# Re-pipelining of the per-block scale, round and residual-split steps after the normalisations, over the Vector, Scalar and GpSimd streams

A Trainium2 kernel in raw Bass, reviewed for correctness before it was run.

## The reference

~~~python
import math
import jax, jax.numpy as jnp
from jax import lax
import numpy as np
D_MODEL = 2048
BATCH = 1
SEQ = 256
DEPTH = 1
N_Q_HEADS = 32
N_KV_HEADS = 4
GROUP = N_Q_HEADS // N_KV_HEADS
HEAD_DIM = 64
ATTN_WIDTH = N_Q_HEADS * HEAD_DIM
KV_WIDTH = N_KV_HEADS * HEAD_DIM
WINDOW = 128
BLOCK = 128
NEG_INF = -1e30
N_BUCKETS = 32
MAX_DISTANCE = 128
LRU_WIDTH = D_MODEL
LRU_BLOCKS = 16
LRU_BLOCK_W = LRU_WIDTH // LRU_BLOCKS
CONV_WIDTH = 4
LRU_C = 8.0
D_FF = 4 * D_MODEL
EPS = 1e-6
IN_SPLITS = (LRU_WIDTH, LRU_WIDTH, ATTN_WIDTH, KV_WIDTH, KV_WIDTH, D_MODEL, D_MODEL)
IN_WIDTH = sum(IN_SPLITS)
def _rms_norm(x, g):
    xf = x.astype(jnp.float32)
    y = xf * lax.rsqrt(jnp.mean(xf * xf, axis=-1, keepdims=True) + EPS)
    return (y * g.astype(jnp.float32)).astype(x.dtype)
def _modulate(h, shift, scale):
    return h * (1.0 + scale[:, None, :]) + shift[:, None, :]
def _causal_depthwise_conv(x, w, b):
    s = x.shape[1]
    xp = jnp.pad(x, ((0, 0), (CONV_WIDTH - 1, 0), (0, 0)))
    y = b
    for k in range(CONV_WIDTH):
        y = y + xp[:, k:k + s] * w[k]
    return y
def _rg_lru(x, wa, ba, wx, bx, lam):
    b_, s, w = x.shape
    xb = x.reshape(b_, s, LRU_BLOCKS, LRU_BLOCK_W)
    r = jax.nn.sigmoid(jnp.einsum("bshi,hij->bshj", xb, wa).reshape(b_, s, w) + ba)
    i = jax.nn.sigmoid(jnp.einsum("bshi,hij->bshj", xb, wx).reshape(b_, s, w) + bx)
    log_a = -LRU_C * r.astype(jnp.float32) * jax.nn.softplus(-lam.astype(jnp.float32))
    a = jnp.exp(log_a)
    mult = jnp.sqrt(-jnp.expm1(2.0 * log_a))
    mult = jnp.where(jnp.arange(s)[None, :, None] == 0, 1.0, mult)
    u = mult * (i * x).astype(jnp.float32)
    def step(h, au):
        a_t, u_t = au
        h = a_t * h + u_t
        return h, h
    h0 = jnp.zeros((b_, w), jnp.float32)
    _, hs = lax.scan(step, h0, (jnp.swapaxes(a, 0, 1), jnp.swapaxes(u, 0, 1)))
    return jnp.swapaxes(hs, 0, 1).astype(x.dtype)
def _t5_causal_bucket(rel):
    max_exact = N_BUCKETS // 2
    relf = jnp.maximum(rel, 1).astype(jnp.float32)
    large = max_exact + (jnp.log(relf / max_exact) / math.log(MAX_DISTANCE / max_exact)
                         * (N_BUCKETS - max_exact)).astype(jnp.int32)
    large = jnp.minimum(large, N_BUCKETS - 1)
    return jnp.where(rel < max_exact, rel, large)
def _band_bias_and_mask(rel_bias, n_blocks):
    qi = jnp.arange(BLOCK)[:, None]
    ki = jnp.arange(2 * BLOCK)[None, :]
    rel = qi + BLOCK - ki
    bucket = _t5_causal_bucket(jnp.maximum(rel, 0))
    bias = jnp.transpose(rel_bias[bucket], (2, 0, 1)).astype(jnp.float32)
    bias = bias.reshape(N_KV_HEADS, GROUP, BLOCK, 2 * BLOCK)
    kpos = jnp.arange(n_blocks)[:, None, None] * BLOCK - BLOCK + ki[None]
    valid = (kpos >= 0) & (rel[None] >= 0) & (rel[None] < WINDOW)
    return bias, valid
def _swa_sink_attention(q, k, v, sinks, rel_bias):
    b_, s, _ = q.shape
    n = s // BLOCK
    bias, valid = _band_bias_and_mask(rel_bias, n)
    q = q.reshape(b_, n, BLOCK, N_KV_HEADS, GROUP, HEAD_DIM)
    def band(t):
        t = t.reshape(b_, s, N_KV_HEADS, HEAD_DIM)
        tp = jnp.pad(t, ((0, 0), (BLOCK, 0), (0, 0), (0, 0)))
        tp = tp.reshape(b_, n + 1, BLOCK, N_KV_HEADS, HEAD_DIM)
        return jnp.concatenate([tp[:, :-1], tp[:, 1:]], axis=2)
    kb, vb = band(k), band(v)
    logits = jnp.einsum("bnqkgd,bnskd->bnkgqs", q, kb,
                        preferred_element_type=jnp.float32) * (HEAD_DIM ** -0.5)
    logits = jnp.where(valid[None, :, None, None], logits + bias[None, None], NEG_INF)
    sink = sinks.astype(jnp.float32).reshape(N_KV_HEADS, GROUP)[None, None, :, :, None, None]
    m = jnp.maximum(jnp.max(logits, axis=-1, keepdims=True), sink)
    e = jnp.exp(logits - m)
    p = e / (jnp.sum(e, axis=-1, keepdims=True) + jnp.exp(sink - m))
    o = jnp.einsum("bnkgqs,bnskd->bnqkgd", p.astype(vb.dtype), vb)
    return o.reshape(b_, s, ATTN_WIDTH)
def first_inputs(seed: int = 0) -> dict:
    key = jax.random.key(seed)
    ks = jax.random.split(key, 24)
    f32 = jnp.float32
    L, D = DEPTH, D_MODEL
    def nrm(k, shape, scale):
        return jax.random.normal(k, shape, f32) * scale
    a_c = jax.random.uniform(ks[12], (L, LRU_WIDTH), f32, 0.9, 0.999)
    a0 = a_c ** (1.0 / LRU_C)
    lam = jnp.log(a0) - jnp.log1p(-a0)
    return {
        "x": nrm(ks[0], (BATCH, SEQ, D), 1.0),
        "c": nrm(ks[1], (BATCH, D), 1.0),
        "w_ada": nrm(ks[2], (L, D, 6 * D), 0.5 * D ** -0.5),
        "b_ada": nrm(ks[3], (L, 6 * D), 0.02),
        "norm1_g": 1.0 + nrm(ks[4], (L, D), 0.02),
        "w_in": nrm(ks[5], (L, D, IN_WIDTH), D ** -0.5),
        "conv_w": nrm(ks[6], (L, CONV_WIDTH, LRU_WIDTH), CONV_WIDTH ** -0.5),
        "conv_b": nrm(ks[7], (L, LRU_WIDTH), 0.02),
        "lru_wa": nrm(ks[8], (L, LRU_BLOCKS, LRU_BLOCK_W, LRU_BLOCK_W), LRU_BLOCK_W ** -0.5),
        "lru_ba": nrm(ks[9], (L, LRU_WIDTH), 0.02),
        "lru_wx": nrm(ks[10], (L, LRU_BLOCKS, LRU_BLOCK_W, LRU_BLOCK_W), LRU_BLOCK_W ** -0.5),
        "lru_bx": nrm(ks[11], (L, LRU_WIDTH), 0.02),
        "lru_lambda": lam,
        "w_lru_out": nrm(ks[13], (L, LRU_WIDTH, D), LRU_WIDTH ** -0.5),
        "w_attn_out": nrm(ks[14], (L, ATTN_WIDTH, D), ATTN_WIDTH ** -0.5),
        "attn_sinks": nrm(ks[15], (L, N_Q_HEADS), 1.0),
        "rel_bias": nrm(ks[16], (N_BUCKETS, N_Q_HEADS), 0.5),
        "w_out": nrm(ks[17], (L, D, D), D ** -0.5),
        "norm2_g": 1.0 + nrm(ks[18], (L, D), 0.02),
        "w_ff1": nrm(ks[19], (L, D, D_FF), D ** -0.5),
        "w_ff2": nrm(ks[20], (L, D_FF, D), D_FF ** -0.5),
        "final_g": 1.0 + nrm(ks[21], (D,), 0.02),
    }
def first_block(x, c, w_ada, b_ada, norm1_g, w_in, conv_w, conv_b, lru_wa, lru_ba, lru_wx,
              lru_bx, lru_lambda, w_lru_out, w_attn_out, attn_sinks, rel_bias, w_out,
              norm2_g, w_ff1, w_ff2, final_g):
    split_idx = list(np.cumsum(IN_SPLITS)[:-1])
    c_act = jax.nn.silu(c)
    for l in range(DEPTH):
        mod = jnp.dot(c_act, w_ada[l]) + b_ada[l]
        shift1, scale1, gate1, shift2, scale2, gate2 = jnp.split(mod, 6, axis=-1)
        h = _modulate(_rms_norm(x, norm1_g[l]), shift1, scale1)
        proj = jnp.einsum("bsd,de->bse", h, w_in[l])
        lru_x, lru_gate, q, k, v, g_a, g_b = jnp.split(proj, split_idx, axis=-1)
        xc = _causal_depthwise_conv(lru_x, conv_w[l], conv_b[l])
        rec = _rg_lru(xc, lru_wa[l], lru_ba[l], lru_wx[l], lru_bx[l], lru_lambda[l])
        y_a = jnp.einsum("bsw,wd->bsd", rec * jax.nn.gelu(lru_gate, approximate=True),
                         w_lru_out[l])
        att = _swa_sink_attention(q, k, v, attn_sinks[l], rel_bias)
        y_b = jnp.einsum("bsw,wd->bsd", att, w_attn_out[l])
        merged = jax.nn.sigmoid(g_a) * y_a + jax.nn.sigmoid(g_b) * y_b
        x = x + gate1[:, None, :] * jnp.einsum("bsd,de->bse", merged, w_out[l])
        h2 = _modulate(_rms_norm(x, norm2_g[l]), shift2, scale2)
        ff = jnp.square(jax.nn.relu(jnp.einsum("bsd,df->bsf", h2, w_ff1[l])))
        x = x + gate2[:, None, :] * jnp.einsum("bsf,fd->bsd", ff, w_ff2[l])
    return _rms_norm(x, final_g)
DEPTH_2 = 2
HEAD_DIM_2 = 128
H_FOX = 6
H_DSA = 6
H_MEM = 4
D_FOX = H_FOX * HEAD_DIM_2
D_DSA = H_DSA * HEAD_DIM_2
D_MEMG = H_MEM * HEAD_DIM_2
D_MIX = D_FOX + D_DSA + D_MEMG
IDX_HEADS = 16
IDX_DIM = 64
INDEX_TOPK = 256
N_MEM = 256
Q_BLOCK = 128
ROPE_THETA = 10000.0
LN_EPS = 1e-5
ALPHA = (2 * DEPTH_2) ** 0.25
BETA = (8 * DEPTH_2) ** -0.25
NEG = -1e30
SPLITS = (
    D_FOX, D_FOX, D_FOX, D_FOX, H_FOX,
    D_DSA, D_DSA, D_DSA, D_DSA,
    IDX_HEADS * IDX_DIM, IDX_DIM, IDX_HEADS,
    D_MEMG, D_MEMG,
)
N_IN = sum(SPLITS)
def rope(x, pos):
    d = x.shape[-1]
    half = d // 2
    inv_freq = ROPE_THETA ** (-jnp.arange(half, dtype=jnp.float32) / half)
    ang = pos.astype(jnp.float32)[:, None] * inv_freq[None, :]
    cos = jnp.cos(ang)[None, :, None, :].astype(x.dtype)
    sin = jnp.sin(ang)[None, :, None, :].astype(x.dtype)
    x1, x2 = x[..., :half], x[..., half:]
    return jnp.concatenate([x1 * cos - x2 * sin, x2 * cos + x1 * sin], axis=-1)
def to_blocks(a):
    b, s = a.shape[0], a.shape[1]
    return jnp.moveaxis(a.reshape(b, s // Q_BLOCK, Q_BLOCK, *a.shape[2:]), 1, 0)
def from_blocks(a):
    a = jnp.moveaxis(a, 0, 1)
    return a.reshape(a.shape[0], a.shape[1] * a.shape[2], *a.shape[3:])
def fox_attention(q, k, v, cum_logf):
    b, s, h, d = q.shape
    scale = d ** -0.5
    key_pos = jnp.arange(s)
    c_keys = jnp.transpose(cum_logf, (0, 2, 1))
    q_pos = key_pos.reshape(s // Q_BLOCK, Q_BLOCK)
    def one_block(args):
        qb, cb, tb = args
        sc = jnp.einsum('bqhd,bkhd->bhqk', qb, k).astype(jnp.float32) * scale
        sc = sc + (jnp.transpose(cb, (0, 2, 1))[:, :, :, None] - c_keys[:, :, None, :])
        causal = tb[:, None] >= key_pos[None, :]
        sc = jnp.where(causal[None, None], sc, NEG)
        p = jax.nn.softmax(sc, axis=-1).astype(v.dtype)
        return jnp.einsum('bhqk,bkhd->bqhd', p, v)
    out = lax.map(one_block, (to_blocks(q), to_blocks(cum_logf), q_pos))
    return from_blocks(out)
def dsa_attention(q, k, v, q_idx, k_idx, w_idx):
    b, s, h, d = q.shape
    topk = min(INDEX_TOPK, s // 4)
    scale = d ** -0.5
    idx_scale = IDX_DIM ** -0.5
    key_pos = jnp.arange(s)
    q_pos = key_pos.reshape(s // Q_BLOCK, Q_BLOCK)
    def one_block(args):
        qb, qib, wb, tb = args
        rel = jax.nn.relu(jnp.einsum('bqhi,bki->bqhk', qib, k_idx).astype(jnp.float32) * idx_scale)
        score = jnp.einsum('bqhk,bqh->bqk', rel, wb.astype(jnp.float32))
        causal = tb[:, None] >= key_pos[None, :]
        score = jnp.where(causal[None], score, NEG)
        _, sel = lax.top_k(score, topk)
        valid = sel <= tb[None, :, None]
        kg = jax.vmap(lambda kk, ii: kk[ii])(k, sel)
        vg = jax.vmap(lambda vv, ii: vv[ii])(v, sel)
        sc = jnp.einsum('bqhd,bqkhd->bhqk', qb, kg).astype(jnp.float32) * scale
        sc = jnp.where(jnp.transpose(valid, (0, 1, 2))[:, None], sc, NEG)
        p = jax.nn.softmax(sc, axis=-1).astype(vg.dtype)
        return jnp.einsum('bhqk,bqkhd->bqhd', p, vg)
    out = lax.map(one_block, (to_blocks(q), to_blocks(q_idx), to_blocks(w_idx), q_pos))
    return from_blocks(out)
def memory_attention(q, k_mem, v_mem):
    scale = q.shape[-1] ** -0.5
    sc = jnp.einsum('bshd,bmhd->bhsm', q, k_mem).astype(jnp.float32) * scale
    p = jax.nn.softmax(sc, axis=-1).astype(v_mem.dtype)
    return jnp.einsum('bhsm,bmhd->bshd', p, v_mem)
def layer_norm(z, g, b):
    zf = z.astype(jnp.float32)
    mu = jnp.mean(zf, axis=-1, keepdims=True)
    var = jnp.mean(jnp.square(zf - mu), axis=-1, keepdims=True)
    out = (zf - mu) * lax.rsqrt(var + LN_EPS) * g.astype(jnp.float32) + b.astype(jnp.float32)
    return out.astype(z.dtype)
def hybrid_layer(x, mem, w_in, b_forget, w_mem_kv, w_out, ln_gain, ln_bias):
    b, s, _ = x.shape
    pos = jnp.arange(s)
    h = jnp.einsum('bsd,dn->bsn', x, w_in)
    offsets = np.cumsum(SPLITS)[:-1].tolist()
    (fq, fk, fv, fg, f_logit,
     dq, dk, dv, dg,
     iq, ik, iw,
     mq, mg) = jnp.split(h, offsets, axis=-1)
    heads = lambda t, nh: t.reshape(b, s, nh, HEAD_DIM_2)
    log_f = jax.nn.log_sigmoid(f_logit.astype(jnp.float32) + b_forget.astype(jnp.float32))
    cum_logf = jnp.cumsum(log_f, axis=1)
    y_fox = fox_attention(heads(fq, H_FOX), heads(fk, H_FOX), heads(fv, H_FOX), cum_logf)
    y_fox = y_fox.reshape(b, s, D_FOX) * jax.nn.silu(fg)
    q_idx = rope(iq.reshape(b, s, IDX_HEADS, IDX_DIM), pos)
    k_idx = rope(ik.reshape(b, s, 1, IDX_DIM), pos)[:, :, 0, :]
    w_idx = iw * (IDX_HEADS ** -0.5)
    y_dsa = dsa_attention(rope(heads(dq, H_DSA), pos), rope(heads(dk, H_DSA), pos), heads(dv, H_DSA),
                          q_idx, k_idx, w_idx)
    y_dsa = y_dsa.reshape(b, s, D_DSA) * jax.nn.silu(dg)
    kv = jnp.einsum('bmd,dn->bmn', mem, w_mem_kv)
    k_mem, v_mem = jnp.split(kv, 2, axis=-1)
    m = mem.shape[1]
    y_mem = memory_attention(heads(mq, H_MEM), k_mem.reshape(b, m, H_MEM, HEAD_DIM_2),
                             v_mem.reshape(b, m, H_MEM, HEAD_DIM_2))
    y_mem = y_mem.reshape(b, s, D_MEMG) * jax.nn.silu(mg)
    y = jnp.concatenate([y_fox, y_dsa, y_mem], axis=-1)
    y = jnp.einsum('bsn,nd->bsd', y, w_out)
    return layer_norm(ALPHA * x + y, ln_gain, ln_bias)
def second_inputs(seed: int = 0) -> dict:
    key = jax.random.key(seed)
    ks = jax.random.split(key, 8)
    x = jax.random.normal(ks[0], (BATCH, SEQ, D_MODEL), jnp.float32)
    mem = jax.random.normal(ks[1], (BATCH, N_MEM, D_MODEL), jnp.float32)
    w_in = jax.random.normal(ks[2], (DEPTH_2, D_MODEL, N_IN), jnp.float32) * D_MODEL ** -0.5
    b_forget = 3.0 + 0.5 * jax.random.normal(ks[3], (DEPTH_2, H_FOX), jnp.float32)
    w_mem_kv = jax.random.normal(ks[4], (DEPTH_2, D_MODEL, 2 * D_MEMG), jnp.float32) * D_MODEL ** -0.5
    w_out = jax.random.normal(ks[5], (DEPTH_2, D_MIX, D_MODEL), jnp.float32) * (D_MIX ** -0.5) * BETA
    ln_gain = 1.0 + 0.05 * jax.random.normal(ks[6], (DEPTH_2, D_MODEL), jnp.float32)
    ln_bias = 0.02 * jax.random.normal(ks[7], (DEPTH_2, D_MODEL), jnp.float32)
    return {"x": x, "mem": mem, "w_in": w_in, "b_forget": b_forget, "w_mem_kv": w_mem_kv,
            "w_out": w_out, "ln_gain": ln_gain, "ln_bias": ln_bias}
def second_block(x, mem, w_in, b_forget, w_mem_kv, w_out, ln_gain, ln_bias):
    h = x
    for l in range(DEPTH_2):
        h = hybrid_layer(h, mem, w_in[l], b_forget[l], w_mem_kv[l], w_out[l], ln_gain[l], ln_bias[l])
    return h
def setup_inputs(seed=0):
    out = dict(first_inputs(seed))
    for name, value in second_inputs(seed + 1).items():
        if name != "x":
            out[name + "_2"] = value
    return out
def reference(
    x, c, w_ada, b_ada, norm1_g, w_in, conv_w, conv_b, lru_wa, lru_ba, lru_wx, lru_bx,
    lru_lambda, w_lru_out, w_attn_out, attn_sinks, rel_bias, w_out, norm2_g, w_ff1, w_ff2,
    final_g, mem_2, w_in_2, b_forget_2, w_mem_kv_2, w_out_2, ln_gain_2, ln_bias_2,
):
    x = first_block(
        x, c, w_ada, b_ada, norm1_g, w_in, conv_w, conv_b, lru_wa, lru_ba, lru_wx, lru_bx,
        lru_lambda, w_lru_out, w_attn_out, attn_sinks, rel_bias, w_out, norm2_g, w_ff1, w_ff2,
        final_g,
    )
    return second_block(
        x, mem_2, w_in_2, b_forget_2, w_mem_kv_2, w_out_2, ln_gain_2, ln_bias_2,
    )
_drawn_inputs = setup_inputs
def setup_inputs(seed=0):
    import zlib
    import numpy as np
    out = dict(_drawn_inputs(seed))
    spreads = {}
    factors = {'norm1_g': 8.0,
     'conv_b': 5.41,
     'lru_wa': 2.68,
     'lru_ba': 8.0,
     'lru_bx': 8.0,
     'attn_sinks': 8.0,
     'rel_bias': 3.42,
     'norm2_g': 5.761,
     'final_g': 2.689,
     'mem_2': 3.666,
     'b_forget_2': 40.752,
     'w_mem_kv_2': 3.523}
    for name, (base, spread) in spreads.items():
        noise = np.random.default_rng([zlib.crc32(name.encode()), seed]).standard_normal(out[name].shape)
        drawn = base * np.exp(spread * noise) if base else spread * noise
        out[name] = __import__('jax').numpy.asarray(drawn.astype(out[name].dtype))
    for name, factor in factors.items():
        out[name] = (out[name] * factor).astype(out[name].dtype)
    return out
~~~

## The kernel before

This version passed the check below.

Parts that the change does not touch are left out, as marked.

~~~python
import math
from collections import namedtuple
from contextlib import ExitStack
from dataclasses import dataclass, field
import numpy as np
import concourse.bass as bass
from concourse import mybir
F32 = mybir.dt.float32
F32R = mybir.dt.float32r
ALU = mybir.AluOpType
ACT = mybir.ActivationFunctionType
AX = mybir.AxisListType
D = 2048
S = 256
NB = D // 128
EPS = 1e-6
LN_EPS = 1e-5
ALPHA = 4 ** 0.25
NEG = -1e30
TAKEN = -3e38
SC1 = 64 ** -0.5
SC2 = 128 ** -0.5
# ... lines 23 to 25 left out
V_LNG, V_LNB, V_C, V_ADA, V_SINK, V_BF = 176, 208, 240, 256, 352, 384
V_END = 396
C_ONE, C_ID, C_DUP, C_SWAP, C_U = 0, 128, 256, 384, 512
C_COS128, C_SIN128, C_COS64, C_SIN64, C_END = 768, 1024, 1280, 1536, 1792
CH = 1024
NRAW = 10
NSP = 4
AHEAD = NSP - 1
PERM = [(b, 8 + b) if b < 8 else (8 + b, 16 + b) for b in range(16)]
# ... lines 35 to 292 left out
def mirrored(ap):
    a = [list(z) for z in ap.ap]
    step, n = a[-1]
    return bass.AP(tensor=ap.tensor, offset=ap.offset + step * (n - 1), ap=a[:-1] + [[-step, n]])
def v32(ap):
    return ap.bitcast(F32)
def pair(t, j):
# ... lines 300 to 303 left out
def _build(nc, ctx, d_x, d_mem, d_vec, d_cst, d_hot, d_relb, d_ada, d_lru, d_w, d_s2, d_out):
# ... lines 305 to 315 left out
    RES = at("RES", [128, NB, S], place(NB * S * 4))
    o_h = place(2 * NB * S * 4)
    Hhi, Hlo = at("Hhi", [128, NB, S], o_h, F32R), at("Hlo", [128, NB, S], o_h + 16384, F32R)
    o_a = place(4 * 16384)
    o_acc = place(4096)
# ... lines 321 to 328 left out
    TG = at("TG", [128, 4, 512], place(4 * 2048))
# ... lines 330 to 336 left out
    LP = at("LP", [128, 3, 2, S], o_lp)
    PT = at("PT", [128, 2, 4, 128], o_pt)
    BT = at("BT", [128, 2, 2, S], o_bt)
    SM = at("SM", [128, 4, 6, 2], o_sm)
    MX8 = at("MX8", [128, 2, 8], o_sm + 192)
    CS, SPH = at("CS", [128, NB], o_sm + 256), at("SPH", [128, NB], o_sm + 320)
    LPS = at("LPS", [128, 8, 16], o_lp)
    LW = [at(f"LW{c}", [128, CH], o_lp + 4096 * c if c < 3 else o_kv + 4096) for c in range(4)]
    hot, relb, gsb = at("hot", [32, 384], o_kv), at("relb", [32, 32], o_kv + 1536), at("gsb", [32, 384], o_kv + 2048)
    sumS, sumT = (LP[:, i, :, :].rearrange("p a s -> p (a s)") for i in range(2))
    Rv, R2, R3, R4 = (BT[:, i // 2, i % 2, :] for i in range(4))
    Rq = LP[:, 2, 0, :]
    acc = [at("acc0", [128, CH], o_acc), at("acc1", [128, CH], o_a)]
    KM, VM = at("KM", [128, 4, S], o_kv), at("VM", [128, 2, 512], o_kv + 4096)
    KT, VT = at("KT", [128, 2, S], o_kv), at("VT", [128, 2, 256], o_kv + 2048)
    XR = at("XR", [128, NB, S], o_a + 32768)
    AT, XC, AA, MM = (at(n, [128, NB, S], o_a + 16384 * i) for i, n in enumerate(("AT", "XC", "AA", "MM")))
    Zh, Zl = at("Zh", [128, NB, S], o_a + 16384, F32R), at("Zl", [128, NB, S], o_a + 32768, F32R)
    TB = at("TB", [128, NB, S], o_a + 16384)
    Gh, Gl = at("Gh", [128, NB, S], o_a, F32R), at("Gl", [128, NB, S], o_a + 32768, F32R)
    MH = [at("Mh0", [128, NB, S], o_a + 16384, F32R), at("Mh1", [128, NB, S], o_a + 16384, F32R)]
    ML = [at("Ml0", [128, NB, S], o_a + 49152, F32R), at("Ml1", [128, NB, S], o_a + 32768, F32R)]
    Fh = [at(f"Fh{i}", [128, 8, S], o_a + 32768 * i, F32R) for i in range(2)]
    Fl = [at(f"Fl{i}", [128, 8, S], o_a + 32768 * i + 8192, F32R) for i in range(2)]
    DQ, DK, DV = at("DQ", [128, 6, S], o_a), at("DK", [128, 6, S], o_a + 6144), at("DV", [128, 2, 768], o_a + 12288)
    FQ, FK, FV = (at("FQ", [128, 6, S], o_a + 18432), at("FK", [128, 6, S], o_a + 24576),
                  at("FV", [128, 2, 768], o_a + 30720))
    MQ, IQ = at("MQ", [128, 4, S], o_a + 36864), at("IQ", [128, 8, S], o_a + 40960)
    Y = at("Y", [128, NB, S], o_a + 49152)
    Yh, Yl = at("Yh", [128, NB, S], o_a + 49152, F32R), at("Yl", [128, NB, S], o_a, F32R)
    IK, SC = at("IK", [128, S], o_acc), at("SC", [128, 384], o_acc + 1024)
    TK, LF = at("TK", [128, 2, 22], o_acc + 2560), at("LF", [128, 2, 6], o_acc + 2752)
    CQ, SMALL = at("CQ", [128, 2, 6], o_acc + 2816), at("SMALL", [128, 6, 16], o_acc + 2880)
    bank = [nc.alloc_psum_tensor(f"bank{i}", [128, 512], F32) for i in range(3)]
    pS2 = nc.alloc_psum_tensor("pS2", [128, 2, 512], F32)
    pS = pS2[:, 0, :]
    pT, pO, pM = (nc.alloc_psum_tensor(f"p{i}", [128, 512], F32) for i in "TOM")
    banks = [bank[0], bank[1], bank[2], pS, pS2[:, 1, :], pO, pT]
    gdram = nc.dram_tensor("gtab", (32, 384), F32, kind="Internal").ap()
    def v(c, n=1):
        return vec[:, c:c + n]
    def tslot(b):
        return TG[:, 2 + (b // 2) % 2, (b % 2) * 256:(b % 2) * 256 + 256]
    def sem(name):
        return ctx.enter_context(nc.semaphore(f"s_{name}"))
# ... lines 382 to 393 left out
    s_mup, s_mu, s_sh, s_zc, s_zs, s_totz, s_td, s_cen, s_cenp = (
        sem(n) for n in ("mup", "mu", "sh", "zc", "zs", "totz", "td", "cen", "cenp"))
    s_xr, s_sl, s_slp, s_hh, s_h, s_hp = (sem(n) for n in ("xr", "sl", "slp", "hh", "h", "hp"))
    s_a1 = sem("a1")
    s_sp, s_gt, s_gsb, s_gms, s_pre, s_lg, s_lt, s_ls, s_lm, s_lu, s_la, s_sr, s_scan = (
# ... lines 399 to 428 left out
    FOLD = {g: n for n, g in enumerate((2, 0, 3, 1, 4, 5, 6, 7, 8, 9, 10, 11))}
# ... lines 430 to 438 left out
    for i, first in enumerate((0, 16, 20, 36, 52)):
        tensors[f"H{i + 1}"] = (Hhi, Hlo)
        ready[f"H{i + 1}"] = lambda kt, i=i, first=first: (s_h, first + (kt // 4 if i == 1 else kt) + 1)
    for i in range(2):
        tensors[f"M{i}"] = (MH[i], ML[i])
# ... lines 444 to 459 left out
    def job_heads(job, l):
        nk = 256 if job.kind == "mem" else 128 * (job.t + 1)
        Q, K, V = {"mem": (MQ, KM, VM), "dsa": (DQ, DK, DV), "fox": (FQ, FK, FV)}[job.kind]
# ... lines 463 to 485 left out
    for l in range(2):
        for name, dst, half, n0, count in (("iq", IQ, 32, 0, 4), ("dq", DQ, 64, 4, 3), ("dk", DK, 64, 7, 3)):
            for j in range(count):
                turned += 16 * (128 // half)
                ropes[name, count * l + j] = (dst, j, half, 10 * l + n0 + j, turned, l)
    plain = {"mq": (MQ, 2), "fq": (FQ, 3), "fk": (FK, 3)}
    by_token = {"dv": (DV, 3), "fv": (FV, 3)}
# ... lines 493 to 499 left out
    def sync(sp):
# ... lines 501 to 505 left out
        for b in range(1, NB, 2):
            sp.wait_ge(s_hh, 64 + b + 1)
            sp.dma_start(d_out[:, b - 1:b + 1, :], RES[:, b - 1:b + 1, :]).then_inc(s_out, 16)
        sp.wait_ge(s_out, 8 * 16)
    def tensor(pe):
# ... lines 511 to 683 left out
        def total_mean(l):
            yield from ticks(1)
            clear("T")
            for src, sem_, count in ((sumT, s_zs, 6 * (l + 1)), (pair(RES, 7), s_sh, 8 * (l + 1))):
                pe.wait_ge(sem_, count)
                for h in range(2):
# ... lines 690 to 693 left out
        def first_mean(l):
# ... lines 695 to 697 left out
            for n in range(4):
                ins = pe.matmul(pS[:, 0:256], ones, RES[:, n, :], start=(n == 0), stop=(n == 3), skip_group_check=True)
            ins.then_inc(s_mup, 1)
            held["S"] = (s_mu, l + 1)
# ... lines 702 to 779 left out
    def scalar(act):
# ... lines 781 to 805 left out
        def norm1(half):
            act.wait_ge(s_a1, half + 1)
            act.wait_ge(s_mod, FOLD[half] + 1)
            for b in range(8 * half, 8 * half + 8):
                act.wait_ge(s_xr, b // 2 + 1)
                act.activation(Hhi[:, b, :], XR[:, b, :], ACT.Identity, scale=A1v[:, b:b + 1],
                               bias=mod[:, b:b + 1]).then_inc(s_hh, 1)
        def gates(j, n):
            yield from ticks(n)
            if j == 0:
# ... lines 816 to 818 left out
                act.wait_ge(s_sp, 2)
                act.wait_ge(s_h, 16)
            for g, bk in ((0, pS), (1, pT)):
                act.wait_ge(s_lg, 2 * j + g + 1)
# ... lines 823 to 852 left out
        def weigh(a, jn, nk):
            L = LP[:, jn % 3, :, 0:nk]
# ... lines 855 to 884 left out
                        act.wait_ge(s_ixq, 16 * l + job.n + 1)
                        act.wait_ge(*lp_user[job.jn - 3])
                        act.activation(LP[:, job.jn % 3, :, 0:nk], pS2[:, :, 0:nk], ACT.Relu, scale=0.125).then_inc(s_ixr, 1)
                    elif job.a >= 0 and step == 2:
                        turned_out(job.a, job_heads(job, l)[0])
                    elif job.a >= 0 and step == 3:
                        b, q = Y0[job.kind] + 2 * job.b, slice(job.t * 128, job.t * 128 + 128)
                        act.wait_ge(s_pv, job.a + 1)
                        act.activation(Y[:, b:b + 2, q], pO[:, 0:256].rearrange("p (a q) -> p a q", a=2), ACT.Copy).then_inc(s_o, 1)
                yield
                for job, step in flight(l, advance):
                    if job.a >= 0 and step == 1:
                        weigh(job.a, job.jn, job_heads(job, l)[0])
                    elif job.a >= 0 and step == 0:
                        exps(job.a, job.jn, job_heads(job, l)[0], False)
                yield
        def gate(j):
            g0, g1, g2 = TG[:, 0, :], TG[:, 1, :], TG[:, 2, :]
            act.wait_ge(s_gb, j + 1)
            if j:
                act.wait_ge(s_ge, j)
            act.activation(g1, g0, ACT.Tanh).then_inc(s_gt2, 1)
            yield
            act.wait_ge(s_ge, j + 1)
            if j == 0:
                act.wait_ge(s_scan, NB)
            act.activation(pair(Zh, j), g2, ACT.Copy).then_inc(s_gf, 1)
        def att_split():
            for q in range(4):
                act.wait_ge(s_mm, sigb7.chunks[q] + 1)
                act.wait_ge(s_o, 32)
                act.activation(Hhi[:, 4 * q:4 * q + 4, :], AT[:, 4 * q:4 * q + 4, :], ACT.Copy).then_inc(s_ath, 1)
                yield
        def merged(j):
            act.wait_ge(s_yb, j + 1)
            if j == 0:
                act.wait_ge(s_h, 20)
            act.activation(pair(Gh, j), TG[:, 1, :], ACT.Copy, scale=0.5).then_inc(s_gh, 1)
            yield
        def squares(n, j, sem_, count):
            act.wait_ge(sem_, count)
            if j == 0:
                act.wait_ge(s_tr, (32, 32, 48, 64)[n])
                if n:
                    act.wait_ge(s_tot, n)
                act.activation(sumS, pair(RES, 0), ACT.Square).then_inc(s_sq, 1)
                return
            if j == 1:
                act.wait_ge(*((s_gl, 8), (s_f, 32), (s_y, 8), (s_y, 16))[n])
            if j >= 3:
                act.wait_ge(s_ss, 6 * n + j - 2)
            act.activation(TG[:, j % 2, :], pair(RES, j), ACT.Square).then_inc(s_sq, 1)
        def blocks(n, kind):
            for q in range(8):
                yield
                for b in (2 * q, 2 * q + 1):
                    act.wait_ge(s_sl, 16 * n + b + 1)
                    if kind == "mod":
                        ins = act.activation(Hhi[:, b, :], tslot(b), ACT.Identity, bias=mod[:, 48 + b:49 + b])
                    elif kind == "rms":
                        ins = act.activation(Hhi[:, b, :], RES[:, b, :], ACT.Copy)
                    elif kind == "ln":
                        ins = act.activation(Hhi[:, b, :], tslot(b), ACT.Identity, bias=v(V_LNB + b))
                    ins.then_inc(s_hh, 1)
        def norm(n):
            yield
            yield from ticks((0, 0, 4, 0)[n])
            act.wait_ge(s_inv, n + 2)
            act.activation(Rq if n == 3 else R4, R3, ACT.Sqrt).then_inc(s_root, 1)
            if n == 3:
                for b in range(NB):
                    act.wait_ge(s_sl, 48 + b + 1)
                    act.activation(RES[:, b, :], tslot(b), ACT.Identity, bias=v(V_LNB + 16 + b)).then_inc(s_hh, 1)
                return
            act.wait_ge(s_mm, past[("H2", "H3", "H4")[n]])
            if n == 0:
                act.wait_ge(s_mod, FOLD[7] + 1)
            yield from blocks(n, ("mod", "rms", "ln")[n])
        def small(l):
            yield from ticks(3)
            act.wait_ge(s_tkp, l + 1)
            act.activation(TK[:, :, :], pM[:, 0:172].rearrange("p (t c) -> p t c", t=2)[:, :, 64:86], ACT.Copy).then_inc(s_tk, 1)
            yield
            act.wait_ge(s_lx, l + 2)
            act.activation(SMALL[:, 1, 0:12], SMALL[:, 0, 0:12], ACT.Exp, scale=-1.0).then_inc(s_le, 1)
        def silu(j, n):
            l = n // 8
            yield from ticks(1)
            act.wait_ge(s_sb, n + 1)
            act.activation(pair(Yh, j), TG[:, 2, :], ACT.Copy).then_inc(s_yh, 1)
        def evac(un):
            ps, j, kind = banks[un.bank], un.j, un.kind
            if kind not in ("ya", "yb", "res", "y"):
                act.wait_ge(s_mm, un.chunks[-1] + 1)
            if kind == "lrux":
                for i in range(2):
                    b = 2 * j + i
                    ins = act.activation(XC[:, b, :], ps[:, i * 256:(i + 1) * 256], ACT.Identity, scale=v(V_CW + 48 + b),
                                         bias=v(V_CB + b))
                ins.then_inc(s_pre, 1)
            elif kind == "q":
                act.activation(pair(AT, j).rearrange("p (a q) -> p a q", q=128),
                               mirrored(ps[:, :].rearrange("p (a q) -> p a q", q=128)), ACT.Copy).then_inc(s_ev["q"], 1)
            elif kind == "k":
                act.activation(pair(KT, 0), ps[:, :], ACT.Copy).then_inc(s_ev["k"], 1)
            elif kind == "v":
                act.activation(VT[:, :, 0:256], ps[:, :].rearrange("p (t c) -> p t c", t=2), ACT.Copy).then_inc(s_ev["v"], 1)
            elif kind == "gate":
                if j:
                    act.wait_ge(s_gt2, j)
                else:
                    act.wait_ge(s_lm, 8)
                act.activation(TG[:, 0, :], ps[:, :], ACT.Square).then_inc(s_ga, 1)
                side.start(gate(j))
            elif kind == "siga":
                act.wait_ge(s_ge, j + 1)
                act.activation(pair(MM, j), ps[:, :], ACT.Tanh, scale=0.5).then_inc(s_ev["siga"], 1)
            elif kind == "sigb":
                act.wait_ge(s_mm, ya_end)
# ... lines 1004 to 1016 left out
            elif kind == "ff1":
# ... lines 1018 to 1020 left out
                else:
                    act.wait_ge(s_h, 36)
                    act.wait_ge(s_tot, 1)
                act.activation(a, ps[:, :], ACT.Relu).then_inc(s_ev["ff1"], 1)
# ... lines 1025 to 1033 left out
            elif kind in plain:
                dst, n = plain[kind]
                if kind == "mq" and j % 2 == 0:
                    act.wait_ge(s_mm, given["layer", j // 2])
                act.activation(pair(dst, j % n), ps[:, :], ACT.Copy).then_inc(s_ev[kind], 1)
            elif kind in by_token:
                dst, n = by_token[kind]
                act.activation(dst[:, :, j % n * 256:j % n * 256 + 256], ps[:, :].rearrange("p (t c) -> p t c", t=2),
                               ACT.Copy).then_inc(s_ev[kind], 1)
            elif kind == "small":
# ... lines 1044 to 1067 left out
        def centred(l, j):
            count = 8 * l + j + 1
            if j == 0:
                act.wait_ge(s_sh, count)
                act.wait_ge(s_tr, 48 + 16 * l)
                act.activation(sumT, pair(RES, 0), ACT.Copy).then_inc(s_zc, 1)
            squares(2 + l, j, s_sh, count)
        def centre_first(l):
# ... lines 1076 to 1079 left out
        act.dma_start(cst[:, 0:C_DUP], d_cst[:, 0:C_DUP]).then_inc(s_cst, 16)
        act.dma_start(RES[:, :, :], d_x).then_inc(s_x, 16)
        act.wait_ge(s_vec, 16)
        act.activation(LPS[:, 0, :], v(V_C, 16), ACT.Tanh, scale=0.5).then_inc(s_ac, 1)
        act.wait_ge(s_x, 16)
        for j in range(8):
            if j >= 2:
                act.wait_ge(s_st, j - 1)
            act.activation(TG[:, j % 2, :], pair(RES, j), ACT.Square).then_inc(s_sq, 1)
        act.wait_ge(s_inv, 1)
        act.activation(R4, R3, ACT.Sqrt).then_inc(s_root, 1)
# ... lines 1091 to 1126 left out
    def vector(dve):
        side, pos, vc = Agenda(), 0, Chain(s_vc)
        def low(i, el):
            dve.wait_ge(s_hi, split_no[i])
            if el.kind == "w":
                s, n = el.ord % NSP, el.n
                dve.tensor_tensor(wlo[:, s, 0:n], raw[el.slot][:, 0:n], v32(whi[:, s, 0:n]), ALU.subtract).then_inc(s_lo, 1)
            else:
                q = el.kt
                dve.tensor_tensor(ML[el.g][:, 4 * q:4 * q + 4, :], raw[el.slot][:, :].rearrange("p (b s) -> p b s", b=4),
                                  v32(MH[el.g][:, 4 * q:4 * q + 4, :]), ALU.subtract).then_inc(s_lo, 1)
        def columns(g):
            dve.wait_ge(s_fold, FOLD[g] + 1)
# ... lines 1140 to 1169 left out
        def root(n, eps, mean):
# ... lines 1171 to 1175 left out
            if mean:
                dve.wait_ge(s_vc, t)
                t = vc.add(dve.tensor_tensor(R2, R2, R3, ALU.subtract))
            dve.wait_ge(s_vc, t)
            dve.reciprocal(R3, R2).then_inc(s_inv, 1)
        def newton(n, r):
# ... lines 1182 to 1187 left out
            dve.wait_ge(s_vc, t)
            dve.tensor_tensor(Rv, r, R3, ALU.mult).then_inc(s_rv, 1)
        def norm1(half):
            c0 = 8 * half
# ... lines 1192 to 1194 left out
            for b in range(c0, c0 + 8):
                dve.wait_ge(s_hh, b + 1)
                dve.wait_ge(s_slp, b + 1)
                dve.tensor_tensor(Hlo[:, b, :], tslot(b), v32(Hhi[:, b, :]), ALU.subtract).then_inc(s_h, 1)
        def log1p_exp(e, d, s, q, p, k):
            dve.wait_ge(s_le, k)
# ... lines 1201 to 1333 left out
                            t_top[t] = vc.add(dve.match_replace(a, MX8[:, t, :], a, TAKEN))
                            if job.n == 7:
                                dve.wait_ge(s_vc, t_top[t])
                                dve.tensor_scalar(a, a, -2e38, NEG, ALU.is_ge, ALU.mult).then_inc(s_top, 1)
                    elif job.kind == "fox" and step == -1:
                        nk, k = 128 * (job.t + 1), job.n % 2
                        dve.wait_ge(s_fxp, 6 * l + job.n + 1)
                        dve.wait_ge(s_cq, l + 1)
                        for i in range(2):
                            h = 2 * job.b + i
                            ins = dve.tensor_scalar(BT[:, k, i, 0:nk], pM[:, i * 256:i * 256 + nk], -1.0,
                                                    CQ[:, job.t, h:h + 1], ALU.mult, ALU.add)
                        ins.then_inc(s_fxd, 1)
                    elif job.a >= 0 and step == 1:
                        inverse(job.a, False)
                yield
                for job, step in flight(l, advance):
                    if job.a < 0 or step:
                        continue
                    nk = 256 if job.kind == "mem" else 128 * (job.t + 1)
                    if job.kind == "mem":
                        bias = None
                    elif job.kind == "dsa":
                        dve.wait_ge(s_cau2, 2 * l + job.t + 1)
                        bias = over(sc_t[job.t], 2)
                    else:
                        dve.wait_ge(s_fxc, 6 * l + job.n + 1)
                        bias = BT[:, job.n % 2, :, 0:nk]
                    softmax(job.a, job.jn, nk, SC2, bias, None)
                yield
        def gate(j, ps):
            g1, g2 = TG[:, 1, :], TG[:, 2, :]
            dve.wait_ge(s_gt2, j + 1)
            dve.scalar_tensor_tensor(out=g1, in0=g1, scalar=1.0, in1=ps[:, :], op0=ALU.add, op1=ALU.mult).then_inc(s_ev["gate"], 1)
            dve.wait_ge(s_ev["gate"], j + 1)
            dve.wait_ge(s_scan, 2 * j + 2)
            if j:
                dve.wait_ge(s_gf, j)
            dve.scalar_tensor_tensor(out=g2, in0=g1, scalar=0.5, in1=pair(MM, j), op0=ALU.mult, op1=ALU.mult).then_inc(s_ge, 1)
            yield
            dve.wait_ge(s_gf, j + 1)
            dve.tensor_tensor(pair(Zl, j), g2, v32(pair(Zh, j)), ALU.subtract).then_inc(s_z, 1)
        def att_split():
            for q in range(4):
                dve.wait_ge(s_ath, q + 1)
                dve.tensor_tensor(Hlo[:, 4 * q:4 * q + 4, :], AT[:, 4 * q:4 * q + 4, :], v32(Hhi[:, 4 * q:4 * q + 4, :]),
                                  ALU.subtract).then_inc(s_h, 1)
                yield
        def merged(j):
            dve.wait_ge(s_gh, j + 1)
            dve.scalar_tensor_tensor(out=pair(Gl, j), in0=TG[:, 1, :], scalar=0.5, in1=v32(pair(Gh, j)), op0=ALU.mult,
                                     op1=ALU.subtract).then_inc(s_gl, 1)
            yield
        def blocks(n, kind, gain, shift):
            for q in range(9):
                yield
                for b in (2 * q - 2, 2 * q - 1):
                    if q:
                        dve.wait_ge(s_hh, 16 * (n + 1) + b + 1)
                        if kind == "rms":
                            ins = dve.tensor_tensor(Hlo[:, b, :], RES[:, b, :], v32(Hhi[:, b, :]), ALU.subtract)
                        else:
                            ins = dve.scalar_tensor_tensor(out=Hlo[:, b, :], in0=tslot(b), scalar=shift(b), in1=v32(Hhi[:, b, :]),
                                                           op0=ALU.add, op1=ALU.subtract)
                        ins.then_inc(s_h, 1)
                for b in (2 * q, 2 * q + 1):
                    if q < 8:
                        if kind == "ln" and b >= 4:
                            dve.wait_ge(s_hp, b - 3)
                        dst = RES[:, b, :] if kind == "rms" else tslot(b)
                        dve.scalar_tensor_tensor(out=dst, in0=RES[:, b, :], scalar=gain(b), in1=Rv, op0=ALU.mult,
                                                 op1=ALU.mult).then_inc(s_sl, 1)
        def centre(j):
            o = RES[:, 2 * j:2 * j + 2, :]
            dve.tensor_tensor(o, o, over(R4, 2), ALU.subtract).then_inc(s_cen, 1)
        def norm(n):
            yield
            if n < 2:
                root(n, EPS, False)
                newton(n, R4)
                dve.wait_ge(s_rv, n + 2)
                if n == 0:
                    dve.wait_ge(s_mod, FOLD[9] + 1)
                    t = vc.add(dve.scalar_tensor_tensor(out=A2v[:, :], in0=mod[:, 64:80], scalar=1.0, in1=v(V_N2, 16), op0=ALU.add,
                                                        op1=ALU.mult))
                    dve.wait_ge(s_vc, t)
                    yield from blocks(0, "mod", lambda b: A2v[:, b:b + 1], lambda b: mod[:, 48 + b:49 + b])
                else:
                    yield from blocks(1, "rms", lambda b: v(V_FG + b), None)
                return
            l = n - 2
            dve.wait_ge(s_totz, l + 1)
            dve.tensor_scalar(R4, pT[:, 0:256], 1.0 / D, None, ALU.mult).then_inc(s_td, 1)
            dve.wait_ge(s_td, l + 1)
            t = vc.add(dve.tensor_tensor(R3, R4, R4, ALU.mult))
            dve.wait_ge(s_vc, t)
            dve.wait_ge(s_tot, n + 1)
            if l == 0:
                for q in range(4):
                    yield
                    centre(2 * q)
                    centre(2 * q + 1)
                root(2, LN_EPS, True)
                newton(2, R4)
                dve.wait_ge(s_rv, 4)
                dve.wait_ge(s_cen, 8)
                yield from blocks(2, "ln", lambda b: v(V_LNG + b), lambda b: v(V_LNB + b))
                return
            root(3, LN_EPS, True)
            for j in range(5):
                centre(j)
            newton(3, Rq)
            dve.wait_ge(s_rv, 5)
            dve.wait_ge(s_cen, 13)
            for b in range(NB):
                if b == 10:
                    dve.wait_ge(s_cenp, 3)
                if b >= 4:
                    dve.wait_ge(s_hh, 64 + b - 3)
                dve.scalar_tensor_tensor(out=tslot(b), in0=RES[:, b, :], scalar=v(V_LNG + 16 + b), in1=Rv, op0=ALU.mult,
                                         op1=ALU.mult).then_inc(s_sl, 1)
        def small(l):
            g1, g2 = TG[:, 1, 0:256], TG[:, 2, 0:256]
            yield from ticks(2)
            dve.wait_ge(s_ikp, l + 1)
            if l:
                dve.wait_ge(s_hp, NB)
            t1 = vc.add(dve.tensor_tensor(g1, pM[:, 0:256], cst[:, C_COS64:C_COS64 + 256], ALU.mult))
            t2 = vc.add(dve.tensor_tensor(g2, pM[:, 256:512], cst[:, C_SIN64:C_SIN64 + 256], ALU.mult))
# ... lines 1463 to 1480 left out
        def rope(name, j):
            dst, b, half, r, count, l = ropes[name, j]
            g0, g1, g2 = (TG[:, i, :].rearrange("p (b s) -> p b s", b=2) for i in range(3))
            cos, sin = (C_COS64, C_SIN64) if half == 32 else (C_COS128, C_SIN128)
# ... lines 1485 to 1490 left out
            if r % 10 == 0:
                dve.wait_ge(s_mm, given["layer", l])
            dve.tensor_tensor(pair(dst, b), TG[:, 1, :], TG[:, 2, :], ALU.add).then_inc(s_rp, 1)
        def silu(un):
            l, j, n = un.j // 8, un.j % 8, un.n
# ... lines 1496 to 1504 left out
            dve.wait_ge(s_yh, n + 1)
            dve.tensor_tensor(pair(Yl, j), g2, v32(pair(Yh, j)), ALU.subtract).then_inc(s_y, 1)
        def shifted(l, j):
            o = RES[:, 2 * j:2 * j + 2, :]
            if j == 0:
                dve.wait_ge(s_mu, l + 1)
            dve.wait_ge(s_ev["y"], 8 * l + j + 1)
            dve.tensor_tensor(o, o, over(R2, 2), ALU.subtract).then_inc(s_sh, 1)
        def first_mean(l):
            yield
# ... lines 1515 to 1519 left out
        def evac(un):
# ... lines 1521 to 1561 left out
            elif kind == "res":
# ... lines 1563 to 1568 left out
                for i in range(2):
                    b = 2 * (j % 8) + i
                    ins = dve.scalar_tensor_tensor(out=RES[:, b, :], in0=ps[:, i * 256:(i + 1) * 256],
                                                   scalar=mod[:, gcol + b:gcol + b + 1], in1=RES[:, b, :], op0=ALU.mult, op1=ALU.add)
                ins.then_inc(s_ev["res"], 1)
            elif kind == "ff1":
                f = j // 4
                b = TG[:, 2 * (j % 2) + 1, :]
                dve.wait_ge(s_fh, j + 1)
                dve.tensor_tensor(pair(Fl[f % 2], j % 4), b, v32(pair(Fh[f % 2], j % 4)), ALU.subtract).then_inc(s_f, 1)
            elif kind == "small":
                side.start(small(j))
# ... lines 1581 to 1584 left out
            elif kind == "y":
                l, j = j // 8, j % 8
                dve.wait_ge(s_mm, un.chunks[-1] + 1)
                if l and j == 0:
                    dve.wait_ge(s_hp, NB)
                dve.scalar_tensor_tensor(out=pair(RES, j), in0=pair(RES, j), scalar=ALPHA, in1=ps[:, :], op0=ALU.mult,
                                         op1=ALU.add).then_inc(s_ev["y"], 1)
                if j == 1:
# ... lines 1593 to 1647 left out
    def gpsimd(pool):
# ... lines 1649 to 1659 left out
        def norm1(half):
            pool.wait_ge(s_a1, half + 1)
            pool.wait_ge(s_mod, FOLD[half] + 1)
            for b in range(8 * half, 8 * half + 8):
                pool.wait_ge(s_xr, b // 2 + 1)
                if b >= 4:
                    pool.wait_ge(s_h, b - 3)
                pool.tensor_scalar(tslot(b), XR[:, b, :], A1v[:, b:b + 1], mod[:, b:b + 1], ALU.mult, ALU.add).then_inc(s_slp, 1)
        def load_bias(b):
            for i, h in enumerate(PERM[b]):
# ... lines 1670 to 1688 left out
                        for t in (0, 1):
                            if job.n == 0:
                                pool.wait_ge(s_ix, 16 * l + 8 * t + 8)
                                causal(sc_t[t], t, 128 * (t + 1), 1, s_cau)
                            else:
                                pool.wait_ge(s_top, 2 * l + t + 1)
                                causal(sc_t[t], t, 128 * (t + 1), 1, s_cau2)
                    elif job.kind == "fox" and step == -1:
                        nk = 128 * (job.t + 1)
                        pool.wait_ge(s_fxd, 6 * l + job.n + 1)
                        causal(BT[:, job.n % 2, :, 0:nk], job.t, nk, 2, s_fxc)
                yield from ticks(2)
        def squares(n, j):
            if 1 <= j < 7:
                if j == 1:
                    pool.wait_ge(s_sq, 9 + 8 * n)
                pool.wait_ge(s_sq, 8 + 8 * n + j + 1)
                if j > 1:
                    pool.wait_ge(s_ss, 6 * n + j - 1)
                pool.tensor_tensor(sumS, sumS, TG[:, j % 2, :], ALU.add).then_inc(s_ss, 1)
        def centred(l, j):
            if 1 <= j < 7:
                if j == 1:
                    pool.wait_ge(s_zc, l + 1)
                else:
                    pool.wait_ge(s_zs, 6 * l + j - 1)
                pool.wait_ge(s_sh, 8 * l + j + 1)
                pool.tensor_tensor(sumT, sumT, pair(RES, j), ALU.add).then_inc(s_zs, 1)
            squares(2 + l, j)
        def centre_first(l):
            yield from ticks(2)
            centred(l, 1)
        def rope(name, j):
            dst, b, half, r, count, l = ropes[name, j]
            g0, g2 = TG[:, 0, :], TG[:, 2, :]
            pool.wait_ge(s_ev[name], j + 1)
            if r % 10 == 0:
                pool.wait_ge(s_ik, l + 1)
            else:
                pool.wait_ge(s_rp, r)
            for p in range(0, 128, 2 * half):
                pool.dma_start(g2[p:p + half, :], g0[p + half:p + 2 * half, :]).then_inc(s_rot, 16)
                pool.dma_start(g2[p + half:p + 2 * half, :], g0[p:p + half, :]).then_inc(s_rot, 16)
        def norm(n):
            yield
            if n == 3:
                pool.wait_ge(s_td, 2)
                pool.wait_ge(s_tot, 4)
                for j in (5, 6, 7):
                    o = RES[:, 2 * j:2 * j + 2, :]
                    pool.tensor_tensor(o, o, over(R4, 2), ALU.subtract).then_inc(s_cenp, 1)
            elif n == 2:
                yield from ticks(4)
                for q in range(8):
                    yield
                    for b in (2 * q, 2 * q + 1):
                        pool.wait_ge(s_sl, 32 + b + 1)
                        pool.tensor_scalar(RES[:, b, :], tslot(b), ones[:, 0:1], v(V_LNB + b), ALU.mult, ALU.add).then_inc(s_hp, 1)
        pool.dma_start(hot[:, :], d_hot).then_inc(s_hot, 16)
        pool.dma_start(relb[:, :], d_relb).then_inc(s_hot, 16)
        pool.wait_ge(s_rv, 1)
        for j in range(8):
            pool.tensor_tensor(XR[:, 2 * j:2 * j + 2, :], RES[:, 2 * j:2 * j + 2, :], over(Rv, 2), ALU.mult).then_inc(s_xr, 1)
        feed(2 * NB + 1)
        for st in steps:
            if st[0] == "mark":
                if st[1] == "norm1":
                    norm1(st[2])
                elif st[1] == "bias":
                    pool.wait_ge(s_gsb, 1)
                    pool.memset(gsb[:, 0:128], NEG).then_inc(s_gms, 1)
                    pool.memset(gsb[:, 256:384], NEG).then_inc(s_gms, 1)
                    pool.wait_ge(s_gms, 2)
                    pool.dma_start(gdram, gsb[:, :]).then_inc(s_g, 16)
                elif st[1] == "lru_weights":
                    pool.wait_ge(s_h, 16)
                    pool.wait_ge(s_sp, 2)
                    for c in range(4):
                        pool.dma_start(LW[c][:, :], d_lru[c]).then_inc(s_lw, 16)
                elif st[1] == "att":
                    side.start(attention())
                elif st[1] == "att_split" or st[1] == "drain":
                    side.flush()
                elif st[1] == "norm":
                    if st[2] == 1:
                        i = max(i for i, el in enumerate(stream) if el.slot == 5)
                        pool.wait_ge(s_freed[done[i][0]], done[i][1])
                        pool.dma_start(cst[:, C_DUP:], d_cst[:, C_DUP:]).then_inc(s_cst2, 16)
                    side.start(norm(st[2]))
                elif st[1] == "jobs":
                    side.start(layer_jobs(st[2]))
                continue
            if st[0] != "unit":
                continue
            un = st[1]
            for c in range(un.nkc):
                feed(un.ahead[c])
                if c < un.nkc - 1:
                    side.tick()
            if un.part == "open":
                continue
            if un.kind == "res" and (un.n < 8 or un.n >= 64):
                squares(un.n // 64, un.j % 8)
            elif un.kind in ("iq", "dq", "dk"):
                rope(un.kind, un.j)
            elif un.kind == "y" and un.j % 8 == 1:
                side.start(centre_first(un.j // 8))
            elif un.kind == "y" and un.j % 8 > 1:
                centred(un.j // 8, un.j % 8)
            side.tick()
        side.flush()
    with nc.Block() as block:
        block.tensor(tensor)
# ... lines 1802 to 1833 left out
def kernel(**inp):
# ... lines 1835 to 1873 left out
    for name, z in o.items():
        arrays[f"in_{name}"] = z
        ap[name] = nc.dram_tensor(f"in_{name}", z.shape, _mybir.dt.from_np(z.dtype), kind="ExternalInput").ap()
    out = nc.dram_tensor("out_0", (128, NB, S), F32, kind="ExternalOutput").ap()
# ... lines 1878 to 1884 left out
~~~

## The change

After each of the first three block normalisations, the sixteen blocks of H are scaled on Vector, rounded to `Hhi` on Scalar and split into `Hlo` on Vector. The change runs the Vector scaling two pairs of blocks ahead, so that all four `tslot` buffers are in use and Scalar finds its input ready when its turn comes. Scalar and GpSimd start their first pair in the step that finishes the statistics instead of one step later. A wait on `s_h` covers reuse of a slot by the deeper pipeline.

~~~diff
--- before.py
+++ after.py
@@ -935,18 +935,18 @@
                 act.wait_ge(s_ss, 6 * n + j - 2)
             act.activation(TG[:, j % 2, :], pair(RES, j), ACT.Square).then_inc(s_sq, 1)
         def blocks(n, kind):
             for q in range(8):
-                yield
                 for b in (2 * q, 2 * q + 1):
                     act.wait_ge(s_sl, 16 * n + b + 1)
                     if kind == "mod":
                         ins = act.activation(Hhi[:, b, :], tslot(b), ACT.Identity, bias=mod[:, 48 + b:49 + b])
                     elif kind == "rms":
                         ins = act.activation(Hhi[:, b, :], RES[:, b, :], ACT.Copy)
-                    elif kind == "ln":
+                    else:
                         ins = act.activation(Hhi[:, b, :], tslot(b), ACT.Identity, bias=v(V_LNB + b))
                     ins.then_inc(s_hh, 1)
+                yield
         def norm(n):
             yield
             yield from ticks((0, 0, 4, 0)[n])
             act.wait_ge(s_inv, n + 2)
@@ -1384,26 +1384,31 @@
             dve.scalar_tensor_tensor(out=pair(Gl, j), in0=TG[:, 1, :], scalar=0.5, in1=v32(pair(Gh, j)), op0=ALU.mult,
                                      op1=ALU.subtract).then_inc(s_gl, 1)
             yield
         def blocks(n, kind, gain, shift):
-            for q in range(9):
+            def scaled(q):
+                for b in (2 * q, 2 * q + 1):
+                    if kind != "rms" and b >= 4:
+                        dve.wait_ge(s_h, 20 + 16 * n + b - 3)
+                        if kind == "ln":
+                            dve.wait_ge(s_hp, b - 3)
+                    dst = RES[:, b, :] if kind == "rms" else tslot(b)
+                    dve.scalar_tensor_tensor(out=dst, in0=RES[:, b, :], scalar=gain(b), in1=Rv, op0=ALU.mult,
+                                             op1=ALU.mult).then_inc(s_sl, 1)
+            scaled(0)
+            scaled(1)
+            for q in range(8):
                 yield
-                for b in (2 * q - 2, 2 * q - 1):
-                    if q:
-                        dve.wait_ge(s_hh, 16 * (n + 1) + b + 1)
-                        if kind == "rms":
-                            ins = dve.tensor_tensor(Hlo[:, b, :], RES[:, b, :], v32(Hhi[:, b, :]), ALU.subtract)
-                        else:
-                            ins = dve.scalar_tensor_tensor(out=Hlo[:, b, :], in0=tslot(b), scalar=shift(b), in1=v32(Hhi[:, b, :]),
-                                                           op0=ALU.add, op1=ALU.subtract)
-                        ins.then_inc(s_h, 1)
                 for b in (2 * q, 2 * q + 1):
-                    if q < 8:
-                        if kind == "ln" and b >= 4:
-                            dve.wait_ge(s_hp, b - 3)
-                        dst = RES[:, b, :] if kind == "rms" else tslot(b)
-                        dve.scalar_tensor_tensor(out=dst, in0=RES[:, b, :], scalar=gain(b), in1=Rv, op0=ALU.mult,
-                                                 op1=ALU.mult).then_inc(s_sl, 1)
+                    dve.wait_ge(s_hh, 16 * (n + 1) + b + 1)
+                    if kind == "rms":
+                        ins = dve.tensor_tensor(Hlo[:, b, :], RES[:, b, :], v32(Hhi[:, b, :]), ALU.subtract)
+                    else:
+                        ins = dve.scalar_tensor_tensor(out=Hlo[:, b, :], in0=tslot(b), scalar=shift(b), in1=v32(Hhi[:, b, :]),
+                                                       op0=ALU.add, op1=ALU.subtract)
+                    ins.then_inc(s_h, 1)
+                if q < 6:
+                    scaled(q + 2)
         def centre(j):
             o = RES[:, 2 * j:2 * j + 2, :]
             dve.tensor_tensor(o, o, over(R4, 2), ALU.subtract).then_inc(s_cen, 1)
         def norm(n):
@@ -1739,12 +1744,12 @@
                     pool.tensor_tensor(o, o, over(R4, 2), ALU.subtract).then_inc(s_cenp, 1)
             elif n == 2:
                 yield from ticks(4)
                 for q in range(8):
-                    yield
                     for b in (2 * q, 2 * q + 1):
                         pool.wait_ge(s_sl, 32 + b + 1)
                         pool.tensor_scalar(RES[:, b, :], tslot(b), ones[:, 0:1], v(V_LNB + b), ALU.mult, ALU.add).then_inc(s_hp, 1)
+                    yield
         pool.dma_start(hot[:, :], d_hot).then_inc(s_hot, 16)
         pool.dma_start(relb[:, :], d_relb).then_inc(s_hot, 16)
         pool.wait_ge(s_rv, 1)
         for j in range(8):
~~~

## The check

The check is the build for the chip, then a run in the instruction-level simulator with its race detector on. The run must end, and the outputs must be finite and agree with the reference within bounds. The ways it can end:

A. it passes
B. a data race: two accesses to the same memory (SBUF, PSUM or DRAM) that nothing orders, a PSUM bank conflict among them
C. a semaphore race: a wait that different increments can meet, or an increment or clear that is not ordered with a wait and can change what the wait sees
D. deadlock or hang: instructions wait on each other for ever, whether the build finds the cycle, the simulator stops, or the run times out
E. NaN or inf turns up in an output or on the way
F. wrong values: finite, but they differ from the reference by more than the check allows
G. a read of memory that was never written or still holds another tile's data, or an access out of bounds
H. the build refuses the kernel: no space, an operand or instruction that the hardware rules do not allow, or a check of the builder such as low-precision accumulation
I. the chip stops the program with an error

## The review, before the run

**Slot reuse in TG (most at risk).** `tslot(b)` has four places, so block b overwrites block b-4. Its readers are Scalar (`Hhi`), Vector (`Hlo`) and, for "ln", GpSimd (`RES`).
- Trip q issues the subtracts of 2q and 2q+1, then `scaled(q + 2)` writes blocks 2q+4 and 2q+5.
- Vector's own read is covered by `dve.wait_ge(s_h, 20 + 16 * n + b - 3)`. Before `blocks(n)`, `s_h` holds 16 from `norm1`, 4 from `att_split` and 16 per earlier norm. That gives 20, 36 and 52, which matches the `first` table for H3, H4 and H5.
- For b=2q+4 the wait asks for base+2q+1, and for b=2q+5 it asks for base+2q+2. Exactly 2q+2 subtracts have been issued, so the wait is neither short nor unreachable.
- Scalar's read is covered because the subtract of b-4 already waited `s_hh` at 16(n+1)+(b-4)+1.
- GpSimd's read is covered by `dve.wait_ge(s_hp, b - 3)`.

**First four slots.** `scaled(0)` and `scaled(1)` now write TG rows 2 and 3 in the step that ends `newton`.
- `root` depends on those statistics.
- `squares` uses only rows 0 and 1.
- The next ff1 evacuation waits `s_h` at 36.

**Read after write on Vector.** The Trainium skill's VectorE page says the pipeline drain does not make a same-engine read after write safe.
- The subtract reads `tslot(b)` or `RES[:, b, :]` only after Scalar's `s_hh`, and Scalar waited `s_sl` for that block. The order goes through semaphores.
- `Rv` is guarded by `s_rv`, `A2v` by the `vc` chain, and centred `RES` by `s_cen` at 8.

**RES.** For "rms", scaling is in place. All `squares` reads precede `s_tot`, and no slot is reused, so omitting the `s_h` wait there is right. For "ln", GpSimd overwrites block b only after `s_sl` 32+b+1, which is the increment of the instruction that read it.

**Hhi and Hlo.** Scalar still waits `s_mm` at `past[...]` before block 0. Vector's `Hlo` write follows through `s_hh`.

**Counts.** `s_sl` gets 4 + 12 = 16 increments per norm, in block order. `s_hh`, `s_h` and `s_hp` still get 16 each. Each has one producing engine here, so a wait cannot be met by a different increment. Replacing `elif kind == "ln"` with `else` changes nothing for the three kinds passed.

**Deadlock by step number (least trusted place).** Let X be the step that ends `newton`.
- Previously Scalar's pair q ran at X+1+q and needed scaling from Vector step X+1+q. Vector's subtract ran at X+2+q.
- Now Scalar's pair q runs at X+q. It needs Vector step X for q<2 and X+q-1 afterwards. The subtract runs at X+1+q, still one step behind Scalar.
- At step X Scalar issues the Sqrt that increments `s_root` before it waits `s_sl`, so Vector can finish `newton`.
- For n=2, X=5 on all three engines: four centring yields match `ticks(4)`. GpSimd pair q runs at step 5+q, and Vector needs it at step 6+q. That slack shrank from two steps to one.
- GpSimd needs scaling from Vector step 5 for q<2 and 4+q afterwards, so the chain goes backwards in steps.
- GpSimd therefore reaches it no later relative to the first layer-1 `rope` wait.

The remaining doubt is that `Agenda`, `ticks` and the Scalar and Vector main loops are not shown. Vector's generator also ends one step earlier than before. Every subtract moves earlier, so PE's H waits are met sooner.

**PSUM, shapes, numerics.** No PSUM access moves. Operands and arithmetic are unchanged, and no new location is read before it is written.

Chances: A 0.88, B 0.04, C 0.01, D 0.04, E 0.005, F 0.01, G 0.005, H 0.005, I 0.005.

Forecast: A

## The result

The version passed the check. It also gave the right result on a Trainium2 chip.

## An earlier try

An earlier version of this change failed with a data race:

~~~text
RaceCondition: Single-core race (core 0)
WRITE(TG_58) without proper synchronization with prior op READ(TG_58) which is DVE instruction #897, but this WRITE is only synchronized with DVE instructions through #893.
Prior Instruction I-30738 : DVE TensorScalarPtr wait:S[s_hh]>=17 out=[dt.float32r@Hlo_53_set:[[4096, 128], [1, 256]]] in=[dt.float32@TG_58_set+1024:[[2048, 128], [1, 256]], dt.float32@mod_55_set+48:[[96, 128], [1, 1]], dt.float32@Hhi_52_set:[[4096, 128], [1, 256]]] op0=AluOpType.add reverse0=False op1=AluOpType.subtract reverse1=False apply_transpose=False is_tensor_scalar_addr=False is_scalar_tensor_tensor=True is_tensor_tensor_scan=False negate_second_output=False  update:S[s_h]++1
Current Instruction I-30741 : DVE TensorScalarPtr out=[dt.float32@TG_58_set+1024:[[2048, 128], [1, 256]]] in=[dt.float32@RES_51_set+1024:[[4096, 128], [1, 256]], dt.float32@A2v_57_set+4:[[16, 128], [1, 1]], dt.float32@BT_72_set:[[1024, 128], [1, 256]]] op0=AluOpType.mult reverse0=False op1=AluOpType.mult reverse1=False apply_transpose=False is_tensor_scalar_addr=False is_scalar_tensor_tensor=True is_tensor_tensor_scan=False negate_second_output=False  update:S[s_sl]++1
  Fi
~~~

From that version to this one:

~~~diff
--- before.py
+++ after.py
@@ -1381,20 +1381,22 @@
                 yield
         def merged(j):
             dve.wait_ge(s_gh, j + 1)
             dve.scalar_tensor_tensor(out=pair(Gl, j), in0=TG[:, 1, :], scalar=0.5, in1=v32(pair(Gh, j)), op0=ALU.mult,
                                      op1=ALU.subtract).then_inc(s_gl, 1)
             yield
         def blocks(n, kind, gain, shift):
             def scaled(q):
                 for b in (2 * q, 2 * q + 1):
-                    if kind == "ln" and b >= 4:
-                        dve.wait_ge(s_hp, b - 3)
+                    if kind != "rms" and b >= 4:
+                        dve.wait_ge(s_h, 20 + 16 * n + b - 3)
+                        if kind == "ln":
+                            dve.wait_ge(s_hp, b - 3)
                     dst = RES[:, b, :] if kind == "rms" else tslot(b)
                     dve.scalar_tensor_tensor(out=dst, in0=RES[:, b, :], scalar=gain(b), in1=Rv, op0=ALU.mult,
                                              op1=ALU.mult).then_inc(s_sl, 1)
             scaled(0)
             scaled(1)
             for q in range(8):
                 yield
                 for b in (2 * q, 2 * q + 1):
                     dve.wait_ge(s_hh, 16 * (n + 1) + b + 1)
~~~

## Which parts matter

Each of these was run through the same check:

- the change without its part at lines 939 to 939 (from `yield`) of the kernel before: deadlocked ("DeadlockException: Deadlock detected! / simulate(): machine quiescent with 11 timeline(s) still parked — deadlock: /   core 0 I-25717: parked on SemWait { wait: SyncWait { sync_type: semaphore, id: 102, ant_name: Some("s_raw2"), wait_mode: sem_ge_imm, wait_value: Some(1152), wait_reg: None }, receive_overhead_ns: 8 }")
- the change without its part at lines 1388 to 1405 (from `for q in range(9):`) of the kernel before: deadlocked ("DeadlockException: Deadlock detected! / simulate(): machine quiescent with 55 timeline(s) still parked — deadlock: /   core 0 I-25665: parked on SemWait { wait: SyncWait { sync_type: semaphore, id: 175, ant_name: Some("s_sl"), wait_mode: sem_ge_imm, wait_value: Some(1), wait_reg: None }, receive_overhead_ns: 8 }")

## Why

**Slot reuse.** `tslot(b)` has four places, so scaling block b overwrites what the split of block b-4 reads. Both are Vector instructions, and program order alone does not satisfy the race detector. The line that orders them is `dve.wait_ge(s_h, 20 + 16 * n + b - 3)`.

The earlier try lacked that line and was refused. The prior read has `mod` offset 48, `Hlo` offset 0 and `s_hh` at 17, so it is the split of block 0 in norm 0. The current write has `A2v` offset 4 and `RES` offset 1024, so it is the scaling of block 4. Both fall in trip q=0.

The older kernel needed no such wait, because its chain was indirect. Trip q split 2q-2 and 2q-1 before scaling 2q. The `s_hh` wait of block 2q-2 goes back through Scalar to that block's `s_sl`. That came from a scaling issued after the split of 2q-4, so the old read was covered.

Running two pairs ahead breaks this chain. In trip 0 the newest `s_hh` wait is for block 1, whose scaling was issued before the split of block 0. The detector reports the write as synchronized only "through #893", while the read is #897.

**The count.** Before `blocks(n)`, `s_h` stands at 20, 36 and 52, as the `first` table gives for H3, H4 and H5. In trip q, blocks 2q+4 and 2q+5 ask for 2q+1 and 2q+2 more, and 2q+2 splits have been issued. The wait neither falls short nor asks for a later increment. For "ln", `s_hp` covers GpSimd's read but not Vector's own. "rms" scales `RES` in place and reuses no slot.

**Step numbers.** Let X be the step that ends `newton`. Scalar now starts pair 0 at X, so Vector must have scaled it by X.
- With Vector's old body restored, the run deadlocked, and the one parked wait printed is on `s_sl` at 1. Among the printed lines that is Scalar's wait for block 0 of norm 0, at step X. The scaling that would raise it stands after the first `yield` of Vector's `blocks`, at X+1. The waiter came one step earlier, and Vector had not reached the increment.
- With the deletion of `yield` at line 939 undone, and the new trailing `yield` kept, Scalar takes two steps per pair. Its pair q then runs at X+1+2q. Vector's split of pair q waits for it at X+1+q, so from q=1 the holder is a step or more late. This run deadlocked too, but the printed wait is on `s_raw2` at 1152, so the link to the late `s_hh` is counted from the code, not shown by the tool.

With all parts in place, and if `ticks` and `Agenda` (left out) count alike on every engine, each pair needed from another engine at one step is produced in the same step or an earlier one.

**Not settled.** Which wait closes each cycle is not shown by the printed messages, and the main loops of Scalar and Vector are left out. The GpSimd move was not removed on its own (not run). Whether the earlier try also raced in norm 2 is not run.

## On a chip

A simulator pass leaves open whether another timing on the chip would expose an ordering gap; here a run on a Trainium2 chip also gave the right result. The Trainium skill's VectorE page warns that the engine's drain does not make a same-engine read after write safe. Whether the earlier try's unordered write after read would give wrong data on a chip is shown by nothing above.

## The review in hindsight

The forecast was right, and two steps decided it. The first was counting the new `s_h` wait against the splits already issued: "Exactly 2q+2 subtracts have been issued, so the wait is neither short nor unreachable." The earlier try shows that this wait is what separates the passing version from a data race.

The second was the step table under "Deadlock by step number", which the review named as its least trusted place. The run with Vector's old body deadlocked, so the moved `yield` needs the early `scaled(0)` as the table says: Scalar's pair q at X+q needs Vector's step X for q<2. The other run kept both yields in Scalar's loop, which neither version has, so it does not show whether the new Vector body would work with Scalar's old loop.

One gap is real but small. The review did not say why the older kernel had needed no `s_h` wait. Tracing `s_hh` back through `s_sl` shows that running two pairs ahead removes a cover that used to come for free.

## What to carry to other kernels

When a software pipeline is made deeper, redo the ordering proof for every reused buffer. A chain through another engine that covered the old distance can stop short of the newest read, even when reader and writer are on the same engine. Where several engines run hand-written step schedules, number the steps of each engine and check that every wait's producer comes no later than its waiter. Where both fall in one step, check the order of waits inside that step as well. Moving a `yield` on one engine without the matching change on another can deadlock such a kernel.
